# A change to a kernel

A Trainium2 kernel in raw Bass. Each change is traced through the code before it is run; then its result is given, and at the end why.

## The inputs

From the reference program:

~~~python
D_MODEL = 1024
BATCH = 1
SEQ = 2048
DEPTH = 1
DEC_BATCH = 8
DEC_SEQ = 4
PAST_LEN = 2048
PAGE_SIZE = 128
W_GROUP = D_MODEL // 4
D_MIX = 4 * W_GROUP
N_HEADS = 4
HEAD_DIM = W_GROUP // N_HEADS
N_IN_COLS = 9 * W_GROUP
CONV_A = 4
CONV_B = 3
RGLRU_C = 8.0
POOL_WINDOWS = (2, 4, 8, 16)
POOL_BUF = max(POOL_WINDOWS) - 1
POOL_GROUP = W_GROUP // len(POOL_WINDOWS)
D_FF = 4 * D_MODEL
Q_BLOCK = 128
SB_BIAS_INIT = -7.0
ALPHA = (2.0 * DEPTH) ** 0.25
BETA = (8.0 * DEPTH) ** -0.25
LN_EPS = 1e-5
kernel_name = "hybrid_parallel_heads_decode_step"
~~~

The reference program's inputs, by name, type and shape:

~~~text
x_prompt: float32 [1, 2048, 1024]
x_sample: float32 [8, 4, 1024]
cache_k: float32 [1, 160, 128, 4, 64]
cache_v: float32 [1, 160, 128, 4, 64]
state_rglru_h: float32 [1, 8, 256]
state_conv_a: float32 [1, 8, 3, 256]
state_conv_b: float32 [1, 8, 2, 256]
state_pool: float32 [1, 8, 15, 256]
page_table: int32 [8, 16]
ln_in_g: float32 [1024]
ln_in_b: float32 [1024]
w_in: float32 [1, 1024, 2304]
conv_a_w: float32 [1, 4, 256]
conv_a_b: float32 [1, 256]
lru_wa: float32 [1, 4, 64, 64]
lru_ba: float32 [1, 256]
lru_wx: float32 [1, 4, 64, 64]
lru_bx: float32 [1, 256]
lru_lambda: float32 [1, 256]
conv_b_w: float32 [1, 3, 256]
sb_bias: float32 [1, 4]
pool_w: float32 [1, 4, 64, 64]
pool_scale: float32 [1, 256]
w_out: float32 [1, 1024, 1024]
ln1_g: float32 [1, 1024]
ln1_b: float32 [1, 1024]
w_ff1: float32 [1, 1024, 4096]
w_ff2: float32 [1, 4096, 1024]
ln2_g: float32 [1, 1024]
ln2_b: float32 [1, 1024]
~~~

## The kernel

This version passes the check below. Parts that the changes do not touch are left out, as marked.

~~~python
from contextlib import ExitStack, contextmanager
import numpy as np
import concourse.bass as bass
from concourse import mybir
F32 = mybir.dt.float32
F32R = mybir.dt.float32r
I32 = mybir.dt.int32
ACT = mybir.ActivationFunctionType
ALU = mybir.AluOpType
P = 128
D = 1024
KT = D // P
SEQ = 2048
DECB, DECT = 8, 4
SMP = DECB * DECT
TOK = SEQ + SMP
BLK = 416
NB = TOK // BLK
ROW = 104
NR = BLK // ROW
NC_IN = 18
FT = 32
HF = FT // 2
NN = 8
# ... lines 25 to 35 left out
HD = 64
# ... lines 37 to 46 left out
EPS = 1e-5
# ... lines 48 to 50 left out
FAR = -1e30
XA, GA, XB, GB, GC, Q, K, V, XP = range(9)
ORDER = [(g, c) for g in (XA, GA, XB, GC, GB, XP, K, V, Q) for c in (0, 1)]
AT = {gc: n for n, gc in enumerate(ORDER)}
K0 = AT[K, 0]
# ... lines 56 to 63 stand in the diff
    return tile[:, a:a + DECB * (halo + DECT)].rearrange("p (b t) -> p b t", b=DECB)
def new_of(tile):
    return tile[:, SEQ:TOK].rearrange("p (b t) -> p b t", b=DECB)
def tile_of(t, k):
    return t[:, bass.ds(k, 1), :].rearrange("p o t -> p (o t)")
# ... lines 69 to 103 left out
SLOTS = N_UNITS + 4
SHARE = (50, 50, SLOTS - ALONE - 100)
SLOT_AT = {}
for _b, _n in enumerate(SHARE):
    for _j in range(_n):
# ... lines 109 to 114 stand in the diff
    return v, i, CHW if a < c else (i + 1) * P, a == c
def build(nc, x_all, w_all, pvec, lnp, rows2, gates_a, gates_x, poolw, sbh, sbr, masks, ident_d, ck, cv, ptab,
          st_h, st_a, st_b, st_p, y_out, kv_out, so_out):
    ctx = ExitStack()
    with ctx:
        def sb(name, shape, dt=F32, stack=ctx):
            return stack.enter_context(nc.sbuf_tensor(name, shape, dt))
        def sem(name):
            return ctx.enter_context(nc.semaphore(name))
        proj_d = nc.dram_tensor("proj_scratch", (NC_IN, P, TOK), F32, kind="Internal").ap()
        x1_d = nc.dram_tensor("x1_scratch", (KT, P, TOK), F32, kind="Internal").ap()
        y_d = nc.dram_tensor("mixed_scratch", (KT, P, TOK), F32, kind="Internal").ap()
# ... lines 127 to 129 left out
        PS = ctx.enter_context(nc.psum_tensor("PS", [P, 8, 512], F32))
        ident = sb("ident", [P, P])
        raw = sb("w_raw", [P, 2, KT * P])
        wh = sb("w_hi", [P, 2, KT * P], F32R)
        wl = sb("w_lo", [P, 2, KT * P], F32R)
        pv = sb("pv", [P, 2, NPV])
        ln_gb = sb("ln_gb", [P, 4, KT])
# ... lines 137 to 140 left out
        bn = sb("bn", [P, 4, 2, 6])
        mv = sb("mv", [P, 4, 2])
        var = sb("var", [P, 4])
        std = sb("std", [P, 4])
        rstd = sb("rstd", [P, 4])
        nmr = sb("nmr", [P, 4])
        gsel = sb("gsel", [P, 2, 3, P])
        lam = sb("lam", [P, 2, 8])
        so = sb("so", [P, 2, SO_N])
        ptb = sb("ptb", [1, DECB * NPG], I32)
        tri = sb("tri", [P, P])
# ... lines 152 to 165 stand in the diff
            MW = SEQ + BUFP + DECB * (BUFP + DECT)
            mx = [sb(f"mx{n}", [P, MW], F32, e2) for n in range(8)]
            qbd = sb("qbd", [P, 2368], F32, e2)
            kqs = sb("kqs", [P, 6, SMP], F32, e2)
            kpg = sb("kpg", [P, RING, 4, 2 * P], F32, e2)
# ... lines 171 to 175 left out
        with ExitStack() as e:
            whc = sb("w_hi_c", [P, KT * P], F32R, e)
            wlc = sb("w_lo_c", [P, KT * P], F32R, e)
            ah = sb("a_hi", [P, KT, BLK], F32R, e)
            al = sb("a_lo", [P, KT, BLK], F32R, e)
            hh = sb("h_hi", [P, KT, BLK], F32R, e)
            hl = sb("h_lo", [P, KT, BLK], F32R, e)
            acc = sb("mlp_sum", [P, KT, BLK], F32, e)
            xr = sb("x_residual", [P, KT, BLK], F32, e)
# ... lines 185 to 209 left out
                    ycs = sb("ycs", [P, 2, SMP], F32, e4)
        def w_hi(n):
            return wh[:, n % 3, :] if n % 3 < 2 else whc[:, :]
        def w_lo(n):
            return wl[:, n % 3, :] if n % 3 < 2 else wlc[:, :]
# ... lines 215 to 227 stand in the diff
        s_xc, s_gps, s_gev = sem("xc_made"), sem("gate_product_done"), sem("gate_evacuated")
        s_mxa, s_mxv = sem("mix_act_made"), sem("mix_dve_made")
        s_mst = [sem("ya_stored"), sem("yb_stored"), sem("yd_stored")]
        s_lam = sem("lambda_step")
        s_mfree = sem("mix_tiles_free")
# ... lines 233 to 257 left out
        s_xfa, s_xfd = sem("x_full_even_made"), sem("x_full_odd_made")
# ... lines 259 to 261 left out
        def wait_apart(eng, sem, value):
            eng.wait_ge(sem, value)
            eng.nop(nofuse=True)
        class Tally:
            def __init__(self, eng, sem):
                self.eng, self.sem, self.base, self.n = eng, sem, 0, 0
            def up(self, ins):
                ins.then_inc(self.sem, 1)
                self.n += 1
            def sync(self):
                wait_apart(self.eng, self.sem, self.base + self.n)
# ... lines 273 to 276 left out
            def loop(self, count, per):
                base, n = self.base, self.n
                with self.eng.Fori(0, count) as i:
                    self.base, self.n = base + n + i * per, 0
                    yield i
                    assert self.n == per, (self.n, per)
                self.base, self.n = base, n + count * per
        block = ctx.enter_context(nc.Block())
        @block.sync
        def _(sp):
            n_const = [0]
# ... lines 288 to 328 stand in the diff
                    sp.dma_start(kqs[:, 2 * n + c, :], src[t + c, :, SEQ:TOK]).then_inc(s_kqs, 16)
            sp.wait_ge(s_pt, 16)
            with sp.Fori(0, NPG // 4) as c:
                for b in range(DECB):
                    ids = [sp.value_load(ptb[0:1, bass.ds(c * 4 + (b * NPG + g), 1)], min_val=0, max_val=ck.shape[0] - 1)
                           for g in range(4)]
                    sp.wait_ge(s_ktr, c * DECB + (b + 1))
                    for g in range(4):
                        sp.dma_start(kpg[:, b % RING, g, :], ck[bass.ds(ids[g], 1)].rearrange("o p n -> p (o n)")).then_inc(
# ... lines 338 to 344 left out
            def load_weights(n):
                sp.wait_ge(s_wl, n + (NC_IN - 1))
                sp.dma_start(raw[:, n % 2, :], w_all[tile_at(n)]).then_inc(s_raw[n % 2], 16)
# ... lines 348 to 367 left out
            def load_v(v):
# ... lines 369 to 371 left out
                sp.dma_start(vst[:, :], kv_out[2 + h // 2, HD * (h % 2):HD * (h % 2) + HD, a * CHW:(a + 1) * CHW]).then_inc(s_vin2, 16)
# ... lines 373 to 384 left out
            def cols(b):
                return slice(b * BLK, (b + 1) * BLK)
            def load_x1(b):
                if b:
                    sp.wait_ge(s_fev, (b - 1) * FT + KT)
                sp.dma_start(xr[:, :, :], x1_d[:, :, cols(b)].rearrange("k p t -> p k t")).then_inc(s_x1in, 16)
            def load_y(b):
                if b:
                    sp.wait_ge(s_bt, NB * KT + b * KT)
                if b > 1:
                    sp.wait_ge(s_out, 16 * NR * (b - 1))
                for k in (0, 6):
                    w = 4 if k == 0 else 2
                    sp.dma_start(yin[:, k:k + w, :], y_d[k:k + w, :, cols(b)].rearrange("k p t -> p k t")).then_inc(s_yin, 16)
            def load_y_attention(b):
# ... lines 400 to 402 left out
                sp.dma_start(yin[:, 4:6, :], y_d[4:6, :, cols(b)].rearrange("k p t -> p k t")).then_inc(s_yin2, 16)
            def store_row(b, j):
                sp.wait_ge(s_row, b * NR + j + 1)
                sp.dma_start(y_out[b * BLK + j * ROW:b * BLK + (j + 1) * ROW], nat3[0:ROW, j, :]).then_inc(s_out, 16)
# ... lines 407 to 410 left out
            def sample_pages(m):
# ... lines 412 to 416 left out
                for g, page in enumerate(ids):
                    sp.dma_start(vpg[:, c, g, :], cv[bass.ds(page, 1)].rearrange("o p n -> p (o n)")).then_inc(s_vin[c], 16)
# ... lines 419 to 434 left out
            for n in range(N_STEPS):
# ... lines 436 to 451 left out
                if b == 3:
# ... lines 453 to 456 left out
                    if r == 44:
                        sp.wait_ge(s_yse, 4)
                        for c in range(2):
                            sp.dma_start(y_d[4 + c, :, SEQ:TOK], ycs[:, c, :]).then_inc(s_yst, 16)
            for j in range(NR):
                store_row(NB - 1, j)
# ... lines 463 to 500 stand in the diff
                pe.wait_ge(s_xc, 2 * c + (1 if what < 2 else 2))
                src = mx[2] if what < 2 else mx[5]
                for a in range(0, TOK, CHW):
                    w = min(CHW, TOK - a)
                    if mixed >= 2:
                        pe.wait_ge(s_gev, mixed - 1)
                    pe.matmul(PS[:, 6 + mixed % 2, 0:w], gsel[:, c, what, :], src[:, a:a + w], start=True, stop=True).then_inc(s_gps, 1)
# ... lines 508 to 510 left out
            def keys(c):
                for b in range(DECB + 1):
                    if b < DECB:
                        pe.wait_ge(s_kin[b % RING], c * (64 * DECB // RING) + 64 * (b // RING + 1))
                        pe.wait_ge(s_kte, c * DECB + (b + 1))
                        for h in range(2):
                            for g in range(4):
                                ins = pe.transpose(PS[:, 2 * (b % 2) + h, g * P:(g + 1) * P],
                                                   kpg[:, b % RING, g, h * P:(h + 1) * P], ident[:, :])
# ... lines 520 to 530 left out
            for c in range(2):
                pe.transpose(PS[0:SMP, 6 + c, 0:P], kqs[:, 4 + c, :], ident[:, :]).then_inc(s_vnt, 1)
            pe.wait_ge(s_qbd, 4)
            pe.sem_inc(s_ktr, RING)
            pe.sem_inc(s_kmm, 2)
            pe.sem_inc(s_sns, 1)
# ... lines 537 to 558 left out
            pe.transpose(PS[0:DECT, 5, 0:P], sS[:, PAST:PAST + DECT], ident[:, :]).then_inc(s_wtr, 1)
# ... lines 560 to 593 left out
            def weigh(v):
# ... lines 595 to 599 left out
                for j in range(4):
                    first = j * P if a == c else 0
# ... lines 602 to 644 left out
            def dense(n):
                kind, b, q, i = step_at(n)
                pe.wait_ge(s_wl, n + (NC_IN + 1))
# ... lines 648 to 652 left out
                for g, k in enumerate(order):
                    if i == 0:
                        if kind == "down":
                            pe.wait_ge(s_hl, b * FT + q * KT + k + 1)
                        elif kind == "up" and q == 0:
                            pe.wait_ge(s_xl, (NB + b) * KT + k + 1)
                        elif kind == "out" and g % 2 == 0:
                            pe.wait_ge(s_yl, b * 4 + g // 2 + 1)
                    w_h, w_l = w_hi(n)[:, k * P:(k + 1) * P], w_lo(n)[:, k * P:(k + 1) * P]
                    pe.matmul(out, w_h, mh_[:, k, :], start=(g == 0), stop=False)
                    pe.matmul(out, w_h, ml_[:, k, :], start=False, stop=False)
                    ins = pe.matmul(out, w_l, mh_[:, k, :], start=False, stop=(g == KT - 1))
# ... lines 665 to 667 left out
            def forward(src, e, j, lnb):
                for k in range(KT):
                    bank = 4 + 2 * (j % 2) + k // 4
                    ins = pe.transpose(PS[0:ROW, bank, (k % 4) * P:(k % 4 + 1) * P], src[:, k, j * ROW:(j + 1) * ROW], ident[:, :])
                ins.then_inc(s_ft, 1)
            def norm1_row(b, j):
                if j == 0:
                    pe.wait_ge(s_oev, (b + 1) * KT)
                if j >= 2:
                    pe.wait_ge(s_nat, NATB + b * NR + j - 1)
                forward(xr, 0, j, 0)
            def norm1_back(b, ks):
                for k in ks:
# ... lines 681 to 687 stand in the diff
                    ins.then_inc(s_bt, 1)
            def norm2_row(b, j):
                if j == 0:
                    pe.wait_ge(s_fev, (b + 1) * FT)
                if j >= 2:
                    pe.wait_ge(s_row, b * NR + j - 1)
# ... lines 694 to 696 left out
            for n in range(N_STEPS):
                b, r = divmod(n - KT, STEPS_B)
                if n == KT:
                    attention_paused(ALONE)
                    for j in range(NR):
                        norm1_row(0, j)
                    norm1_back(0, range(KT))
                if b >= 0:
# ... lines 705 to 715 left out
                    if b >= 1 and r == 8:
                        pe.wait_ge(s_row, b * NR)
                    if b == 3 and 8 <= r < 40:
                        sample_values(r - 8)
                if n in SLOT_AT:
                    attention(SLOT_AT[n])
                dense(n)
            for j in range(NR):
                norm2_row(NB - 1, j)
# ... lines 725 to 762 stand in the diff
                    w = min(CHW, TOK - a)
                    act.wait_ge(s_gps, n + 1)
                    act.activation(dst[:, a:a + w], PS[:, 6 + n % 2, 0:w], func, bias=bias, scale=scale).then_inc(s_gev, 1)
                    n += 1
                return n
            act.wait_ge(s_vnt, 2)
            for c in range(2):
                act.activation(vnat[:, c * P:(c + 1) * P], PS[0:SMP, 6 + c, 0:P], ACT.Copy).then_inc(s_vnat, 1)
            act.sem_inc(s_kte, 2)
            n = 0
            act.wait_ge(s_const, CONST_ALL)
            act.wait_ge(s_lam, 1)
            own.up(act.activation(lam[:, :, 1], lam[:, :, 0], ACT.Exp, scale=-1.0))
# ... lines 776 to 789 left out
            def pooled(c):
# ... lines 791 to 794 left out
                act.sem_inc(s_mxa, 1)
            def new_scores():
                act.wait_ge(s_zn, 1)
                act.activation(sS[:, PAST:PAST + DECT], PS[:, 5, 0:DECT], ACT.Sigmoid, bias=bias_h[:, NH:NH + 1], scale=HD ** -0.5)
                act.activation(nS[:, PAST:PAST + DECT], PS[:, 5, 0:DECT], ACT.Sigmoid, bias=nbias_h[:, NH:NH + 1],
                               scale=-HD ** -0.5).then_inc(s_sns, 1)
            def keys(c):
                for b in range(DECB):
                    act.wait_ge(s_ktr, c * DECB + (b + RING + 1))
                    act.wait_ge(s_kmm, c * DECB + (b + 1))
                    act.activation(kts[:, b % 2, :, :], PS[:, 2 * (b % 2):2 * (b % 2) + 2, :], ACT.Copy).then_inc(s_kte, 1)
# ... lines 806 to 808 left out
                act.activation(nS[:, own_c], PS[:, 4, :], ACT.Sigmoid, bias=nbias_h[:, NH:NH + 1], scale=-HD ** -0.5).then_inc(s_sns, 1)
# ... lines 810 to 817 left out
            for g in range(4):
                act.wait_ge(s_wtr, g + 1)
                act.activation(wtS[:, 4 * g:4 * g + 4, :].rearrange("p a b -> p (a b)"), PS[:, g, :], ACT.Copy).then_inc(s_wte, 1)
            act.wait_ge(s_wtr, 5)
            act.activation(wtN[:, :], PS[0:DECT, 5, 0:P], ACT.Copy).then_inc(s_wte, 1)
            pooled(1)
            def round_q(w):
# ... lines 825 to 827 left out
                act.activation(qs[:, w % 2, :], qst[:, :], ACT.Copy).then_inc(s_qhi, 1)
            def round_k(v):
# ... lines 830 to 832 left out
                act.activation(khl[:, v % 2, 0, :], kst[:, :], ACT.Copy).then_inc(s_khi, 1)
            def round_v(v):
# ... lines 835 to 837 left out
                act.activation(vhl[:, :, 0:HD], PS[:, 4, 0:4 * HD].rearrange("p (j d) -> p j d", d=HD), ACT.Copy).then_inc(s_vhi, 1)
            def sigmoids(t):
# ... lines 840 to 848 left out
                act.activation(nP[:, t % 6, 0:w], PS[:, 6, 0:w], ACT.Sigmoid, scale=-HD ** -0.5, bias=nbias_h[:, h:h + 1]).then_inc(s_sn, 1)
            def round_w(t):
# ... lines 851 to 855 left out
                act.activation(wth[:, 0:nj, i * P:(i + 1) * P], PS[:, 5 + 2 * (t % 2), 0:w].rearrange("p (j q) -> p j q", q=P),
                               ACT.Copy).then_inc(s_wth, 1)
            def low_part(w):
# ... lines 859 to 861 left out
                act.activation(ytm[:, :], PS[HD:P, 3, :], ACT.Copy).then_inc(s_ylow, 1)
# ... lines 863 to 875 left out
            def hi_ahead(n):
# ... lines 877 to 880 left out
                act.wait_ge(s_raw[n % 2], 16 * (NC_IN // 2 + 1 + n // 2))
                act.activation(w_hi(n), raw[:, n % 2, :], ACT.Copy).then_inc(s_wh, 1)
            def hidden(n):
# ... lines 884 to 888 left out
                act.activation(hf[:, f % 2, :], PS[:, n % 3, 0:BLK], ACT.Relu).then_inc(s_r, 1)
# ... lines 890 to 892 left out
                act.activation(hh[:, i, :], hf[:, f % 2, :], ACT.Copy).then_inc(s_hh, 1)
            def split_y(b, g):
# ... lines 895 to 901 left out
                act.activation(ah[:, k:k + 2, :], yin[:, k:k + 2, :], ACT.Copy).then_inc(s_yh, 1)
            def row_std(e):
                j = e % NR
                act.wait_ge(s_ve, NB + e + 1)
                act.activation(std[0:ROW, j:j + 1], var[0:ROW, j:j + 1], ACT.Sqrt).then_inc(s_std, 1)
            def row_norm(e, n1):
                j = e % NR
                act.wait_ge(s_nmr, NB + n1 + 1)
                bank = 4 + 2 * (j % 2)
                if j == 0:
                    act.wait_ge(s_yl, (n1 // NR + 1) * 4)
                norm(PS[0:ROW, bank:bank + 2, :].rearrange("p a b -> p (a b)"), nat3[0:ROW, j, :], j, j)
            def norm1_rows(b, js):
                e = NR * max(0, 2 * b - 1)
                for j in js:
                    row_std(e + j)
                for j in js:
                    row_norm(e + j, b * NR + j)
            def norm1_back(b, ks):
                for k in ks:
                    if k % 2 == 0:
# ... lines 923 to 931 stand in the diff
            round_q(0)
            round_k(0)
            for tau in range(ALONE):
                attention(tau)
            for g in range(4):
# ... lines 937 to 959 left out
                        norm1_back(b, (6, 7))
                    if b >= 1 and r in (1, 3, 5, 7):
                        norm2_std(b - 1, r // 2)
            for j in range(NR):
                norm2_std(NB - 1, j)
# ... lines 965 to 1020 stand in the diff
            def conv(dst, src, c, col, taps, halo, bias):
                ext = ext_of(src, halo)
                dst_s = dst[:, SEQ:TOK].rearrange("p (b t) -> p b t", b=DECB)
                for j in range(taps):
                    for d_, s_ in ((dst[:, 0:SEQ], src[:, j:j + SEQ]), (dst_s, ext[:, :, j:j + DECT])):
                        if j == 0:
                            own.up(dve.tensor_scalar(d_, s_, pv[:, c, col:col + 1], bias, ALU.mult, ALU.add))
                        else:
                            own.up(dve.scalar_tensor_tensor(out=d_, in0=s_, scalar=pv[:, c, col + j:col + j + 1], in1=d_,
                                                            op0=ALU.mult, op1=ALU.add))
                    own.sync()
            dve.wait_ge(s_const, CONST_ALL)
            op(dve.tensor_scalar(nbias_h[:, :], bias_h[:, :], -1.0, None, ALU.mult))
            L = lambda n: lam[:, :, n]
            lamv = pv[:, :, PLAM]
            op(dve.tensor_scalar(L(4), lamv, -1.0, None, ALU.mult))
            dve.tensor_tensor(L(0), lamv, L(4), ALU.max).then_inc(s_lam, 1)
            dve.wait_ge(s_act, 1)
            dve.tensor_scalar(L(2), L(1), 1.0, None, ALU.add).then_inc(s_lam, 1)
# ... lines 1040 to 1049 left out
            dve.tensor_scalar(L(7), L(5), RC / 2, None, ALU.mult).then_inc(s_lam, 1)
            op(dve.memset(qbd[:, :], 0.0))
            dve.wait_ge(s_kqs, 96)
            for h in range(NH):
                rows = slice(HD * (h % 2), HD * (h % 2) + HD)
                a = (h // 2) * P + h * DECT
                dst = qbd[rows, a:a + DECB * 272].rearrange("p (b s) -> p b s", s=272)[:, :, 0:DECT]
                dve.tensor_copy(dst, kqs[rows, h // 2, :].rearrange("p (b t) -> p b t", b=DECB)).then_inc(s_qbd, 1)
            def sample_weights():
# ... lines 1059 to 1066 left out
                dve.tensor_tensor(sS[:, :], sS[:, :], pS[:, 1:W + 1], ALU.mult).then_inc(s_ws, 1)
            for c in range(2):
# ... lines 1069 to 1071 left out
                dve.sem_inc(s_xc, 1)
# ... lines 1073 to 1093 left out
                dve.tensor_tensor(T(6), T(6), T(1), ALU.mult).then_inc(s_mxv, 1)
                dve.wait_ge(s_mxv, 2 * c + 1)
                dve.sem_inc(s_mfree, 1)
# ... lines 1097 to 1107 left out
                dve.tensor_tensor(T(4), T(4), T(2), ALU.mult).then_inc(s_mxv, 1)
                dve.wait_ge(s_mxv, 2 * c + 2)
                dve.sem_inc(s_mfree, 1)
# ... lines 1111 to 1143 left out
                dve.sem_inc(s_xc, 1)
                dve.sem_inc(s_mfree, 1)
            def round_q(w):
                dve.wait_ge(s_qhi, w + 1)
                dve.tensor_tensor(qs[HD:P, w % 2, :], qst[HD:P, :], qs[HD:P, w % 2, :].bitcast(F32), ALU.subtract).then_inc(s_qlo, 1)
            def round_k(v):
                dve.wait_ge(s_khi, v + 1)
                dve.tensor_tensor(khl[:, v % 2, 1, :], kst[:, :], khl[:, v % 2, 0, :].bitcast(F32), ALU.subtract).then_inc(s_klo, 1)
            def round_v(v):
                dve.wait_ge(s_vhi, v + 1)
                dve.tensor_tensor(vhl[:, :, HD:P], PS[:, 4, 0:4 * HD].rearrange("p (j d) -> p j d", d=HD), vhl[:, :, 0:HD].bitcast(F32),
                                  ALU.subtract).then_inc(s_vlo, 1)
# ... lines 1156 to 1162 left out
            def mult(t):
# ... lines 1164 to 1190 left out
            def lo_ahead(n):
                if n >= N_STEPS:
                    return
                dve.wait_ge(s_wh, n + (NC_IN + 1))
                dve.tensor_tensor(w_lo(n), raw[:, n % 2, :], w_hi(n).bitcast(F32), ALU.subtract).then_inc(s_wl, 1)
            def result(n):
# ... lines 1197 to 1199 left out
                if kind == "out":
                    if o == 0:
                        dve.wait_ge(s_x1in, 16 * (b + 1))
                    dve.scalar_tensor_tensor(out=xr[:, o, :], in0=xr[:, o, :], scalar=ALPHA, in1=ps, op0=ALU.mult,
                                             op1=ALU.add).then_inc(s_oev, 1)
                elif q == 0:
                    if o == 0 and b:
                        dve.wait_ge(s_ft, NR * (2 * b + 1))
                    dve.scalar_tensor_tensor(out=acc[:, o, :], in0=xr[:, o, :], scalar=ALPHA, in1=ps, op0=ALU.mult,
                                             op1=ALU.add).then_inc(s_fev, 1)
                else:
                    dve.tensor_tensor(acc[:, o, :], acc[:, o, :], ps, ALU.add).then_inc(s_fev, 1)
            def hidden_lo(n):
# ... lines 1213 to 1215 left out
                dve.tensor_tensor(hl[:, i, :], hf[:, f % 2, :], hh[:, i, :].bitcast(F32), ALU.subtract).then_inc(s_hl, 1)
            def split_y(b, g):
                k = KORD[2 * g]
                dve.wait_ge(s_yh, b * 4 + g + 1)
                dve.tensor_tensor(al[:, k:k + 2, :], yin[:, k:k + 2, :], ah[:, k:k + 2, :].bitcast(F32), ALU.subtract).then_inc(s_yl, 1)
            def row_var(e):
# ... lines 1222 to 1228 left out
                dve.tensor_scalar(var[0:ROW, j:j + 1], mv[0:ROW, j, 1:2], EPS, None, ALU.add).then_inc(s_ve, 1)
            def row_rstd(e):
                j = e % NR
                dve.wait_ge(s_std, NB + e + 1)
                op(dve.reciprocal(rstd[0:ROW, j:j + 1], std[0:ROW, j:j + 1]))
            def norm1_rows(b, js):
# ... lines 1235 to 1237 left out
                for j in js:
                    row_rstd(e + j)
                    dve.scalar_tensor_tensor(out=nmr[0:ROW, j:j + 1], in0=mv[0:ROW, j, 0:1], scalar=-1.0,
                                             in1=rstd[0:ROW, j:j + 1], op0=ALU.mult, op1=ALU.mult).then_inc(s_nmr, 1)
            def norm1_back(b, ks):
                for k in ks:
                    if k % 2:
                        dve.wait_ge(s_bt, (NB + b) * KT + k + 1)
                        dve.tensor_scalar(xr[:, k, :], PS[:, 4 + k % 4, 0:BLK], ln_gb[:, 2, k:k + 1], ln_gb[:, 3, k:k + 1],
                                          ALU.mult, ALU.add).then_inc(s_xfd, 1)
                for k in ks:
                    dve.wait_ge(s_xh, (NB + b) * KT + k + 1)
                    dve.tensor_tensor(al[:, k, :], xr[:, k, :], ah[:, k, :].bitcast(F32), ALU.subtract).then_inc(s_xl, 1)
            def norm2_row(b, j):
# ... lines 1252 to 1260 left out
                dve.scalar_tensor_tensor(out=row, in0=row, scalar=rstd[0:ROW, j:j + 1], in1=gb2[0:ROW, 1, :], op0=ALU.mult,
                                         op1=ALU.add).then_inc(s_row, 1)
            def sample_result():
                dve.wait_ge(s_vnuse, DECB)
                for h in range(NH):
                    rows = slice(HD * (h % 2), HD * (h % 2) + HD)
                    src = PS[rows, 3, 64 * (h // 2):64 * (h // 2) + DECB * 8].rearrange("p (b s) -> p b s", s=8)
                    src = src[:, :, DECT * (h % 2):DECT * (h % 2) + DECT]
                    dve.tensor_copy(ycs[rows, h // 2, :].rearrange("p (b t) -> p b t", b=DECB), src).then_inc(s_yse, 1)
# ... lines 1270 to 1309 left out
            for j in range(NR):
                norm2_row(NB - 1, j)
        @block.gpsimd
        def _(pool):
            own = Tally(pool, s_pool)
# ... lines 1315 to 1322 stand in the diff
                for dst, t in ((mx[0][:, BUFA:BUFA + SEQ], XA), (mx[1][:, 0:SEQ], GA)):
                    pool.dma_start(dst, proj_d[AT[t, c], :, 0:SEQ]).then_inc(s_mld[0], 16)
                pool.dma_start(ext_of(mx[0], BUFA)[:, :, BUFA:], new_of(proj_d[AT[XA, c]])).then_inc(s_mld[0], 16)
                pool.dma_start(ext_of(mx[0], BUFA)[:, :, 0:BUFA], st_a[c]).then_inc(s_mld[0], 16)
                pool.dma_start(mx[1][:, SEQ:TOK], proj_d[AT[GA, c], :, SEQ:TOK]).then_inc(s_mld[0], 16)
                pool.dma_start(hs[:, c, :], st_h[c]).then_inc(s_mld[0], 16)
                pool.wait_ge(s_mxv, 2 * c + 1)
                pool.dma_start(y_d[0 + c], mx[6][:, 0:TOK]).then_inc(s_mst[0], 16)
                pool.wait_ge(s_mfree, 3 * c + 1)
                pool.dma_start(mx[0][:, 0:TOK], proj_d[AT[XB, c]]).then_inc(s_mld[1], 16)
                pool.dma_start(mx[1][:, 0:TOK], proj_d[AT[GC, c]]).then_inc(s_mld[1], 16)
                pool.dma_start(mx[2][:, 0:TOK], proj_d[AT[GB, c]]).then_inc(s_mld[1], 16)
                pool.dma_start(ext_of(mx[3], BUFB)[:, :, 0:BUFB], st_b[c]).then_inc(s_mld[1], 16)
                pool.wait_ge(s_mxv, 2 * c + 2)
                pool.dma_start(y_d[2 + c], mx[4][:, 0:TOK]).then_inc(s_mst[1], 16)
                pool.wait_ge(s_mfree, 3 * c + 2)
                pool.dma_start(mx[0][:, BUFP:BUFP + SEQ], proj_d[AT[XP, c], :, 0:SEQ]).then_inc(s_mld[2], 16)
                pool.dma_start(ext_of(mx[0], BUFP)[:, :, BUFP:], new_of(proj_d[AT[XP, c]])).then_inc(s_mld[2], 16)
                pool.dma_start(ext_of(mx[0], BUFP)[:, :, 0:BUFP], st_p[c]).then_inc(s_mld[2], 16)
                pool.wait_ge(s_mxa, c + 1)
                pool.dma_start(y_d[6 + c], mx[6][:, 0:TOK]).then_inc(s_mst[2], 16)
# ... lines 1344 to 1361 left out
def kernel(**inputs):
# ... lines 1363 to 1370 left out
    w_all = np.concatenate([w_in, w_o, w_1[:NN]] + iteration)
# ... lines 1372 to 1418 left out
~~~

## The check

Each version is built for the chip and then run in the instruction-level simulator with its race detector on. The run must end, and the outputs must be finite and agree with the reference within bounds. A version can fail by a data race, a semaphore race, a deadlock, NaN or inf, wrong values, a read of memory that it has not written, or a refusal by the build. The simulator fills memory that was never written with NaN and refuses most reads of bytes that still belong to an earlier tile.

## Change 1, to the kernel above

~~~diff
--- before.py
+++ after.py
@@ -56,8 +56,8 @@
 PCW, PCB, PBA, PBX, PLAM, PBW, PSC, PINV, NPV = 0, 4, 5, 6, 7, 8, 11, 12, 13
 SO_H, SO_A, SO_B, SO_P = 0, 1 + DECB, 1 + DECB + BUFA * (1 + DECB), 1 + DECB + (BUFA + BUFB) * (1 + DECB)
 SO_N = (1 + DECB) * (1 + BUFA + BUFB + BUFP)
-NAT0 = NR
-NATB = NAT0 + NR * NB
+NATB = NR * NB
+XFB = NB * KT // 2
 CONST_ALL = 16 * 18
 def ext_of(tile, halo):
     a = SEQ + halo
@@ -109,6 +109,15 @@
         SLOT_AT[base_of(_b) + 8 + _j] = ALONE + sum(SHARE[:_b]) + _j
 KORD = (0, 1, 2, 3, 6, 7, 4, 5)
 NEED = (4, 8, 12, 16, 16)
+GRP = 4
+P_STEPS = [(p, b) for b in range(NB) for p in range(GRP)] + [(p, b) for p in range(GRP, NC_IN) for b in range(NB)]
+N_P = len(P_STEPS)
+STG = 4
+STORES = [16 * len(range(u, N_P, STG)) for u in range(STG)]
+def p_slot(p):
+    return (p + 2) % 4
+def last_p_step(p):
+    return max(j for j, (q, b) in enumerate(P_STEPS) if q == p)
 def unit(t):
     v, i = divmod(t, 4)
     c, h, a = SETS[v]
@@ -152,14 +161,28 @@
         above = sb("above_diagonal", [P, P], F32R)
         ident_r = sb("ident_r", [P, P], F32R)
         with ExitStack() as e1:
-            xh = sb("x_hi", [P, KT, TOK], F32R, e1)
-            xl = sb("x_lo", [P, KT, TOK], F32R, e1)
+            whp = sb("w_hi_p", [P, 2, KT * P], F32R, e1)
+            wlp = sb("w_lo_p", [P, 2, KT * P], F32R, e1)
+            xha = sb("x_hi", [P, NB - 1, KT, BLK], F32R, e1)
+            xla = sb("x_lo", [P, NB - 1, KT, BLK], F32R, e1)
+            rows_a = sb("rows_a", [P, NR, D], F32, e1)
+            xf = sb("x_full", [P, 4, BLK], F32, e1)
+            stage = sb("stage", [P, STG, BLK], F32, e1)
             with ExitStack() as e:
-                xin = sb("xin", [P, NR, D], F32, e)
-                nat1 = sb("nat1", [P, NR, D], F32, e)
-                t1 = sb("t1", [P, KT, BLK], F32, e)
+                xhb = sb("x_hi_last", [P, KT, BLK], F32R, e)
+                xlb = sb("x_lo_last", [P, KT, BLK], F32R, e)
             with ExitStack() as e:
-                stage = sb("stage", [P, 2, TOK], F32, e)
+                rows_b = sb("rows_b", [P, NR, D], F32, e)
+        def x_hi(b):
+            return xha[:, b, :, :] if b < NB - 1 else xhb[:, :, :]
+        def x_lo(b):
+            return xla[:, b, :, :] if b < NB - 1 else xlb[:, :, :]
+        def x_rows(b):
+            return rows_b if b % 2 else rows_a
+        def wp_hi(p):
+            return wh[:, p_slot(p), :] if p_slot(p) < 2 else whp[:, p_slot(p) - 2, :]
+        def wp_lo(p):
+            return wl[:, p_slot(p), :] if p_slot(p) < 2 else wlp[:, p_slot(p) - 2, :]
         with ExitStack() as e2:
             wtS = sb("wtS", [P, NPG, P], F32, e2)
             wtN = sb("wtN", [DECT, P], F32, e2)
@@ -215,13 +238,13 @@
         s_const = sem("const_in")
         s_raw = [sem("raw_in0"), sem("raw_in1")]
         s_wh, s_wl = sem("w_hi_made"), sem("w_lo_made")
-        s_xin, s_t1st = sem("xin_in"), sem("x1_stored")
+        s_xin, s_t1st = [sem("xin_in_a"), sem("xin_in_b")], [sem("x1_stored_a"), sem("x1_stored_b")]
         s_ve, s_std, s_nmr = sem("var_made"), sem("std_made"), sem("nmr_made")
         s_nat = sem("tile_normalised")
         s_bt = sem("back_transposed")
-        s_xh, s_xf, s_xl = sem("x_hi_made"), sem("x_full_made"), sem("x_lo_made")
-        s_grp, s_ev1 = sem("proj_group_done"), sem("proj_evacuated")
-        s_stg = [sem("stage_stored0"), sem("stage_stored1")]
+        s_xh, s_xl = sem("x_hi_made"), sem("x_lo_made")
+        s_pst, s_ev1 = sem("proj_step_done"), sem("proj_evacuated")
+        s_stg = [sem(f"stage_stored{n}") for n in range(STG)]
         s_act, s_dve, s_pool = sem("act_own"), sem("dve_own"), sem("pool_own")
         s_mld = [sem("mix_loaded_a"), sem("mix_loaded_b"), sem("mix_loaded_d")]
         s_mzero = sem("mix_halo_zeroed")
@@ -288,41 +311,69 @@
             def const(dst, src):
                 sp.dma_start(dst, src).then_inc(s_const, 16)
                 n_const[0] += 16
-            def load_raw(slot, tile):
-                sp.dma_start(raw[:, slot, :], w_all[bass.ds(tile, 1)].rearrange("o p n -> p (o n)")).then_inc(
-                    s_raw[slot], 16)
-            sp.sem_inc(s_nat, NAT0)
+            def load_raw(p):
+                if p >= 2:
+                    sp.wait_ge(s_wl, p - 1)
+                sp.dma_start(raw[:, p % 2, :], w_all[p]).then_inc(s_raw[p % 2], 16)
+            def load_rows(b):
+                if b >= 2:
+                    sp.wait_ge(s_bt, (b - 1) * KT)
+                for j in range(NR):
+                    at = b * BLK + j * ROW
+                    sp.dma_start(x_rows(b)[0:ROW, j, :], x_all[at:at + ROW]).then_inc(s_xin[b % 2], 16)
+            def store_x1(b, k):
+                sp.wait_ge(s_xfa, b * 4 + k // 2 + 1)
+                sp.wait_ge(s_xfd, b * 4 + k // 2 + 1)
+                sp.dma_start(x1_d[k:k + 2, :, b * BLK:(b + 1) * BLK].rearrange("k p t -> p k t"), xf[:, k % 4:k % 4 + 2, :]).then_inc(s_t1st[k // 2 % 2], 16)
+            def store_stage(j):
+                p, b = P_STEPS[j]
+                dst = kv_out[p - K0] if K0 <= p < K0 + 4 else proj_d[p]
+                sp.wait_ge(s_ev1, j + 1)
+                sp.dma_start(dst[:, b * BLK:(b + 1) * BLK], stage[:, j % STG, :]).then_inc(s_stg[j % STG], 16)
             const(ident[:, :], ident_d)
             const(ln_gb[:, :, :], lnp)
-            load_raw(0, 0)
-            load_raw(1, 1)
-            with sp.Fori(0, NB) as b:
-                sp.wait_ge(s_nat, b * NR + NAT0)
-                sp.dma_start(xin[0:ROW], x_all[bass.ds(b * BLK, BLK)].rearrange("(j p) d -> p j d", p=ROW)).then_inc(
-                    s_xin, 16)
+            load_rows(0)
+            load_raw(0)
+            load_raw(1)
+            load_rows(1)
+            load_raw(2)
+            load_raw(3)
             const(pv[:, :, :], pvec)
             const(mask[:, :], masks)
             const(bias_h[:, 0:NH], sbh)
             const(bias_h[:, NH:NH + 1], sbr)
+            for b in range(NB):
+                store_x1(b, 0)
+                if b:
+                    store_stage(b * GRP - 4)
+                    store_stage(b * GRP - 3)
+                store_x1(b, 2)
+                if b:
+                    store_stage(b * GRP - 2)
+                store_x1(b, 4)
+                store_x1(b, 6)
+                if b + 2 < NB:
+                    load_rows(b + 2)
+                if b == 0:
+                    load_raw(4)
+                    load_raw(5)
+                if b:
+                    store_stage(b * GRP - 1)
             sp.wait_ge(s_mzero, 1)
             for c in range(2):
                 for n, src in enumerate((gates_a, gates_x, poolw)):
                     for h in range(2):
                         const(gsel[HD * h:HD * h + HD, c, n, HD * h:HD * h + HD], src[2 * c + h])
             assert n_const[0] == CONST_ALL
-            def proj_steps(first, last, dst):
-                with sp.Fori(first // 2, last // 2) as i:
-                    for u in range(2):
-                        sp.wait_ge(s_wl, i * 2 + (u + 1))
-                        load_raw(u, i * 2 + (u + 2))
-                        sp.wait_ge(s_ev1, i * 10 + (5 * u + 10))
-                        sp.dma_start(dst[bass.ds(i * 2 + (u - (first if dst is kv_out else 0)), 1)].rearrange(
-                            "o p t -> p (o t)"), stage[:, u, :]).then_inc(s_stg[u], 16)
-            proj_steps(0, K0, proj_d)
-            proj_steps(K0, K0 + 4, kv_out)
-            proj_steps(K0 + 4, NC_IN, proj_d)
-            for u in range(2):
-                sp.wait_ge(s_stg[u], 16 * (NC_IN // 2) + 16)
+            for j in range((NB - 1) * GRP, N_P):
+                p, b = P_STEPS[j]
+                store_stage(j)
+                if b == NB - 1 and p + 6 < NC_IN + 2:
+                    load_raw(p + 6)
+            for u in range(STG):
+                sp.wait_ge(s_stg[u], STORES[u])
+            for m in s_t1st:
+                sp.wait_ge(m, 16 * NB * 2)
             sp.dma_start(ptb[:, :], ptab).then_inc(s_pt, 16)
             for c in range(2):
                 for n, (src, t) in enumerate(((proj_d, AT[Q, 0]), (kv_out, 0), (kv_out, 2))):
@@ -463,38 +514,42 @@
             sp.wait_ge(s_out, 16 * NR * NB)
         @block.tensor
         def _(pe):
-            def back(b, base, nat, ks=range(KT)):
-                for k in ks:
-                    if k >= 4:
-                        pe.wait_ge(s_xf, b * KT + (base + k - 3))
-                    for j in range(NR):
-                        ins = pe.transpose(PS[:, 4 + k % 4, j * ROW:(j + 1) * ROW], nat[0:ROW, j, k * P:(k + 1) * P],
-                                           ident[0:ROW, 0:ROW])
-                    ins.then_inc(s_bt, 1)
-            def step(slot, out, moving, first, last):
+            def turn_back(b, k):
+                if k == 0:
+                    pe.wait_ge(s_nat, NR * (b + 1))
+                if k >= 4 or b:
+                    pe.wait_ge(s_xfd if k % 2 else s_xfa, b * 4 + (k - 4) // 2 + 1)
+                for j in range(NR):
+                    ins = pe.transpose(PS[:, 4 + k % 4, j * ROW:(j + 1) * ROW], x_rows(b)[0:ROW, j, k * P:(k + 1) * P],
+                                       ident[0:ROW, 0:ROW])
+                ins.then_inc(s_bt, 1)
+            def project(j):
+                p, b = P_STEPS[j]
+                pe.wait_ge(s_wl, p + 1)
+                if j >= 3:
+                    pe.wait_ge(s_ev1, j - 2)
+                out = PS[:, j % 3, 0:BLK]
                 for k in range(KT):
-                    mh, ml = moving(k)
-                    w_h, w_l = wh[:, slot, k * P:(k + 1) * P], wl[:, slot, k * P:(k + 1) * P]
-                    pe.matmul(out, w_h, mh, start=(first and k == 0), stop=False)
-                    pe.matmul(out, w_h, ml, start=False, stop=False)
-                    ins = pe.matmul(out, w_l, mh, start=False, stop=(last and k == KT - 1))
-                return ins
+                    if p == 0:
+                        pe.wait_ge(s_xl, b * KT + k + 1)
+                    w_h, w_l = wp_hi(p)[:, k * P:(k + 1) * P], wp_lo(p)[:, k * P:(k + 1) * P]
+                    pe.matmul(out, w_h, x_hi(b)[:, k, :], start=(k == 0), stop=False)
+                    pe.matmul(out, w_h, x_lo(b)[:, k, :], start=False, stop=False)
+                    ins = pe.matmul(out, w_l, x_hi(b)[:, k, :], start=False, stop=(k == KT - 1))
+                ins.then_inc(s_pst, 1)
             pe.wait_ge(s_const, 32)
-            with pe.Fori(0, NB) as b:
-                pe.wait_ge(s_nat, b * NR + (NAT0 + NR))
-                back(b, 0, nat1)
-            pe.wait_ge(s_xh, NB * KT)
-            pe.wait_ge(s_xl, NB * KT)
-            with pe.Fori(0, NC_IN // 2) as i:
-                for u in range(2):
-                    pe.wait_ge(s_wh, i * 2 + (u + 1))
-                    pe.wait_ge(s_wl, i * 2 + (u + 1))
-                    for b in range(NB):
-                        pe.wait_ge(s_ev1, i * 10 + (5 * u + b + 1))
-                        cols = slice(b * BLK, (b + 1) * BLK)
-                        step(u, PS[:, b, 0:BLK], lambda k: (xh[:, k, cols], xl[:, k, cols]), True, True).then_inc(s_grp, 1)
+            for k in range(KT):
+                turn_back(0, k)
+            for b in range(NB):
+                for p in range(GRP):
+                    if b + 1 < NB and p >= 2:
+                        for k in range(4 * p - 8, 4 * p - 4):
+                            turn_back(b + 1, k)
+                    project(b * GRP + p)
+            for j in range(NB * GRP, N_P):
+                project(j)
             pe.wait_ge(s_const, CONST_ALL)
-            pe.wait_ge(s_ev1, NB * NC_IN + NB)
+            pe.wait_ge(s_ev1, N_P)
             mixed = 0
             def mixer_product(c, what):
                 nonlocal mixed
@@ -681,7 +736,7 @@
                     if k == 0:
                         pe.wait_ge(s_nat, NATB + b * NR + NR)
                     if k >= 4:
-                        pe.wait_ge(s_xfd if k % 2 else s_xfa, b * 4 + (k - 4) // 2 + 1)
+                        pe.wait_ge(s_xfd if k % 2 else s_xfa, XFB + b * 4 + (k - 4) // 2 + 1)
                     for j in range(NR):
                         ins = pe.transpose(PS[:, 4 + k % 4, j * ROW:(j + 1) * ROW], nat3[0:ROW, j, k * P:(k + 1) * P],
                                            ident[0:ROW, 0:ROW])
@@ -725,38 +780,68 @@
         @block.scalar
         def _(act):
             own = Tally(act, s_act)
-            def split_hi(slot, uses):
-                act.wait_ge(s_raw[slot], uses * 16)
-                act.activation(wh[:, slot, :], raw[:, slot, :], ACT.Copy).then_inc(s_wh, 1)
+            def split_hi(p):
+                act.wait_ge(s_raw[p % 2], 16 * (p // 2 + 1))
+                if p >= 4:
+                    act.wait_ge(s_pst, last_p_step(p - 4) + 1)
+                act.activation(wp_hi(p), raw[:, p % 2, :], ACT.Copy).then_inc(s_wh, 1)
             def norm(src, dst, j, col):
                 act.activation(dst, src, ACT.Identity, bias=nmr[0:ROW, col:col + 1], scale=rstd[0:ROW, col:col + 1]).then_inc(s_nat, 1)
-            def back_hi(b, base, full, hi, ks=range(KT)):
-                for k in ks:
-                    wait_apart(act, s_xf, b * KT + (base + k + 1))
-                    act.activation(hi(k), full[:, k, :], ACT.Copy).then_inc(s_xh, 1)
-            act.wait_ge(s_const, 32)
-            split_hi(0, 1)
-            split_hi(1, 1)
-            with act.Fori(0, NB) as b:
+            def block_std(b):
                 act.wait_ge(s_ve, b + 1)
                 act.activation(std[0:ROW, :], var[0:ROW, :], ACT.Sqrt).then_inc(s_std, 1)
+            def block_norm(b):
                 act.wait_ge(s_nmr, b + 1)
                 for j in range(NR):
-                    norm(xin[0:ROW, j, :], nat1[0:ROW, j, :], j, j)
-                back_hi(b, 0, t1, lambda k: xh[:, k, bass.ds(b * BLK, BLK)])
-                act.wait_ge(s_xf, b * KT + KT)
-                act.dma_start(x1_d[:, :, bass.ds(b * BLK, BLK)].rearrange("k p t -> p k t"), t1[:, :, :]).then_inc(s_t1st, 16)
-            act.sem_inc(s_ev1, 5)
-            act.sem_inc(s_stg[0], 16)
-            act.sem_inc(s_stg[1], 16)
-            act.wait_ge(s_t1st, 16 * NB + 16)
-            with act.Fori(0, NC_IN // 2) as i:
-                for u in range(2):
-                    act.wait_ge(s_stg[u], i * 16 + 16)
-                    for b in range(NB):
-                        act.wait_ge(s_grp, i * 10 + (5 * u + b + 1))
-                        act.activation(stage[:, u, b * BLK:(b + 1) * BLK], PS[:, b, 0:BLK], ACT.Copy).then_inc(s_ev1, 1)
-                    split_hi(u, i + 2)
+                    norm(x_rows(b)[0:ROW, j, :], x_rows(b)[0:ROW, j, :], j, j)
+            def block_back(b, ks):
+                for k in ks:
+                    if k % 2 == 0:
+                        q = b * 4 + k // 2
+                        act.wait_ge(s_bt, b * KT + k + 1)
+                        if q >= 2:
+                            act.wait_ge(s_t1st[q % 2], 16 * (q // 2))
+                            act.wait_ge(s_xl, b * KT + k - 3)
+                        act.activation(xf[:, k % 4, :], PS[:, 4 + k % 4, 0:BLK], ACT.Identity, bias=ln_gb[:, 1, k:k + 1],
+                                       scale=ln_gb[:, 0, k:k + 1]).then_inc(s_xfa, 1)
+                        wait_apart(act, s_xfa, b * 4 + k // 2 + 1)
+                    else:
+                        act.wait_ge(s_xfd, b * 4 + k // 2 + 1)
+                    act.activation(x_hi(b)[:, k, :], xf[:, k % 4, :], ACT.Copy).then_inc(s_xh, 1)
+            def put_out(j):
+                act.wait_ge(s_pst, j + 1)
+                if j >= STG:
+                    act.wait_ge(s_stg[j % STG], 16 * (j // STG))
+                act.activation(stage[:, j % STG, :], PS[:, j % 3, 0:BLK], ACT.Copy).then_inc(s_ev1, 1)
+            act.wait_ge(s_const, 32)
+            block_std(0)
+            block_norm(0)
+            split_hi(0)
+            split_hi(1)
+            block_std(1)
+            for b in range(NB):
+                j = (b - 1) * GRP
+                if b:
+                    put_out(j)
+                    put_out(j + 1)
+                block_back(b, range(4))
+                if b:
+                    put_out(j + 2)
+                block_back(b, range(4, KT))
+                if b == 0:
+                    split_hi(2)
+                    split_hi(3)
+                if b + 1 < NB:
+                    block_norm(b + 1)
+                if b + 2 < NB:
+                    block_std(b + 2)
+                if b:
+                    put_out(j + 3)
+            for j in range((NB - 1) * GRP, N_P):
+                p, b = P_STEPS[j]
+                put_out(j)
+                if b == NB - 1 and p + 4 < NC_IN + 2:
+                    split_hi(p + 4)
             def gates(n0, c, dst, func, bias, scale=1.0):
                 n = n0
                 for a in range(0, TOK, CHW):
@@ -923,9 +1008,9 @@
                         act.wait_ge(s_bt, (NB + b) * KT + k + 1)
                         act.activation(xr[:, k, :], PS[:, 4 + k % 4, 0:BLK], ACT.Identity, bias=ln_gb[:, 3, k:k + 1],
                                        scale=ln_gb[:, 2, k:k + 1]).then_inc(s_xfa, 1)
-                        wait_apart(act, s_xfa, b * 4 + k // 2 + 1)
+                        wait_apart(act, s_xfa, XFB + b * 4 + k // 2 + 1)
                     else:
-                        act.wait_ge(s_xfd, b * 4 + k // 2 + 1)
+                        act.wait_ge(s_xfd, XFB + b * 4 + k // 2 + 1)
                     act.activation(ah[:, k, :], xr[:, k, :], ACT.Copy).then_inc(s_xh, 1)
             def norm2_std(b, j):
                 row_std(NR * min(2 * b + 2, 2 * NB - 1) + j)
@@ -965,56 +1050,73 @@
         @block.vector
         def _(dve):
             own = Tally(dve, s_dve)
-            def split_lo(slot, n_hi):
-                dve.wait_ge(s_wh, n_hi)
-                dve.tensor_tensor(wl[:, slot, :], raw[:, slot, :], wh[:, slot, :].bitcast(F32), ALU.subtract).then_inc(s_wl, 1)
-            def moments(srcs, width, seq):
-                for j, src in enumerate(srcs):
+            def split_lo(p):
+                dve.wait_ge(s_wh, p + 1)
+                dve.tensor_tensor(wp_lo(p), raw[:, p % 2, :], wp_hi(p).bitcast(F32), ALU.subtract).then_inc(s_wl, 1)
+            def block_var(b):
+                dve.wait_ge(s_xin[b % 2], 16 * NR * (b // 2 + 1))
+                for j in range(NR):
                     for h in range(2):
-                        ins = dve.bn_stats(bn[0:ROW, j, h, :], src[:, h * 512:(h + 1) * 512])
+                        ins = dve.bn_stats(bn[0:ROW, j, h, :], x_rows(b)[0:ROW, j, h * 512:(h + 1) * 512])
                 own.up(ins)
                 own.sync()
-                for j in range(width):
+                if b:
+                    dve.wait_ge(s_nmr, b)
+                for j in range(NR):
                     ins = dve.bn_aggr(mv[0:ROW, j, :], bn[0:ROW, j, :, :])
                 own.up(ins)
                 own.sync()
-                dve.tensor_scalar(var[0:ROW, 0:width], mv[0:ROW, 0:width, 1], EPS, None, ALU.add).then_inc(s_ve, 1)
-                dve.wait_ge(s_std, seq + 1)
-                own.up(dve.reciprocal(rstd[0:ROW, 0:width], std[0:ROW, 0:width]))
+                if b:
+                    dve.wait_ge(s_std, b)
+                dve.tensor_scalar(var[0:ROW, :], mv[0:ROW, :, 1], EPS, None, ALU.add).then_inc(s_ve, 1)
+            def block_nmr(b):
+                dve.wait_ge(s_std, b + 1)
+                if b:
+                    dve.wait_ge(s_nat, NR * b)
+                own.up(dve.reciprocal(rstd[0:ROW, :], std[0:ROW, :]))
                 own.sync()
-                dve.scalar_tensor_tensor(out=nmr[0:ROW, 0:width], in0=mv[0:ROW, 0:width, 0], scalar=-1.0,
-                                         in1=rstd[0:ROW, 0:width], op0=ALU.mult, op1=ALU.mult).then_inc(s_nmr, 1)
-            def back_lo(b, base, full, hi, lo, which, ks=range(KT)):
-                ks = list(ks)
-                for n in range(len(ks) + 1):
-                    if n < len(ks):
-                        k = ks[n]
-                        dve.wait_ge(s_bt, b * KT + (base + k + 1))
-                        dve.tensor_scalar(full(k), PS[:, 4 + k % 4, 0:BLK], ln_gb[:, which, k:k + 1], ln_gb[:, which + 1, k:k + 1],
-                                          ALU.mult, ALU.add).then_inc(s_xf, 1)
-                    if n:
-                        k = ks[n - 1]
-                        dve.wait_ge(s_xf, b * KT + (base + k + 1))
-                        dve.wait_ge(s_xh, b * KT + (base + k + 1))
-                        dve.tensor_tensor(lo(k), full(k), hi(k).bitcast(F32), ALU.subtract).then_inc(s_xl, 1)
+                dve.scalar_tensor_tensor(out=nmr[0:ROW, :], in0=mv[0:ROW, :, 0], scalar=-1.0, in1=rstd[0:ROW, :], op0=ALU.mult,
+                                         op1=ALU.mult).then_inc(s_nmr, 1)
+            def block_back(b, ks):
+                for k in ks:
+                    if k % 2:
+                        q = b * 4 + k // 2
+                        dve.wait_ge(s_bt, b * KT + k + 1)
+                        if q >= 2:
+                            dve.wait_ge(s_t1st[q % 2], 16 * (q // 2))
+                            dve.wait_ge(s_xh, b * KT + k - 3)
+                        dve.tensor_scalar(xf[:, k % 4, :], PS[:, 4 + k % 4, 0:BLK], ln_gb[:, 0, k:k + 1], ln_gb[:, 1, k:k + 1],
+                                          ALU.mult, ALU.add).then_inc(s_xfd, 1)
+                        for d in (k - 1, k):
+                            dve.wait_ge(s_xh, b * KT + d + 1)
+                            dve.tensor_tensor(x_lo(b)[:, d, :], xf[:, d % 4, :], x_hi(b)[:, d, :].bitcast(F32), ALU.subtract).then_inc(s_xl, 1)
             dve.memset(gsel[:, :, :, :], 0.0).then_inc(s_mzero, 1)
             dve.wait_ge(s_tri, 1)
             dve.tensor_copy(above[:, :], tri[:, :])
-            dve.sem_inc(s_t1st, 16)
             dve.wait_ge(s_const, 32)
             dve.tensor_copy(ident_r[:, :], ident[:, :]).then_inc(s_sel, 1)
-            split_lo(0, 1)
-            split_lo(1, 2)
-            with own.loop(NB, 3) as b:
-                dve.wait_ge(s_xin, b * 16 + 16)
-                moments([xin[0:ROW, j, :] for j in range(NR)], NR, b)
-                dve.wait_ge(s_t1st, b * 16 + 16)
-                cols = bass.ds(b * BLK, BLK)
-                back_lo(b, 0, lambda k: t1[:, k, :], lambda k: xh[:, k, cols], lambda k: xl[:, k, cols], 0)
-            with dve.Fori(0, NC_IN // 2) as i:
-                for u in range(2):
-                    dve.wait_ge(s_grp, i * 10 + (5 * u + 5))
-                    split_lo(u, i * 2 + (u + 3))
+            block_var(0)
+            block_nmr(0)
+            split_lo(0)
+            split_lo(1)
+            block_var(1)
+            for b in range(NB):
+                block_back(b, range(4))
+                if b + 1 < NB:
+                    block_nmr(b + 1)
+                block_back(b, range(4, KT))
+                if b == 0:
+                    split_lo(2)
+                    split_lo(3)
+                if b + 2 < NB:
+                    block_var(b + 2)
+            for p in range(GRP, NC_IN + 2):
+                split_lo(p)
+            dve.wait_ge(s_pst, N_P)
+            for u in range(STG):
+                dve.wait_ge(s_stg[u], STORES[u])
+            for m in s_t1st:
+                dve.wait_ge(m, 16 * NB * 2)
             def op(ins):
                 own.up(ins)
                 own.sync()
@@ -1315,8 +1417,8 @@
             own.op(pool.memset(tri[:, :], 0.0))
             pool.affine_select(out=tri[:, :], in_=tri[:, :], compare_op=ALU.is_gt, fill=FAR, base=0, pattern=[[-1, P]],
                                channel_multiplier=1).then_inc(s_tri, 1)
-            for u in range(2):
-                pool.wait_ge(s_stg[u], 16 * (NC_IN // 2) + 16)
+            for u in range(STG):
+                pool.wait_ge(s_stg[u], STORES[u])
             for c in range(2):
                 if c:
                     pool.wait_ge(s_mfree, 3 * c)
~~~

### Trace

1. Hunks in order.
- Constants: `NAT0` goes, `NATB = NR * NB` (20), new `XFB = 20`.
- `P_STEPS`, `STG = 4`, `STORES`, `p_slot`, `last_p_step`.
- SBUF: `whp`, `wlp`, `xha`, `xla`, `rows_a`, `xf`, `stage`, with `xhb`/`xlb` sharing bytes with `rows_b`.
- Semaphores: `s_xin` and `s_t1st` become pairs, `s_stg` four, `s_pst` replaces `s_grp`, `s_xf` goes.
- SP: unrolled loads, x1 stores, stage stores, final waits.
- PE: `turn_back` on banks 4 to 7, `project` on banks 0 to 2.
- ACT, DVE: block functions, `put_out`, `split_hi`/`split_lo`; later `s_xfa`/`s_xfd` waits shifted by `XFB`.
- Pool: waits on four `STORES`.

2. Space from the start of `e1`: `whp` 8192, `wlp` 8192, `xha` 4·8·416·4 = 53248, `xla` 53248, `rows_a` 16384, `xf` 6656, `stage` 6656, sum 152576. The larger tail is `xhb`+`xlb` = 26624, total 179200. The old peak was 133120 + 16384 + 16384 + 13312 = 179200. The peak is identical, so it fits.

3. Counts. `P_STEPS` has 20 + 14·5 = 90 entries. `STORES` is 16·(23, 23, 22, 22). `s_nat` gets 4 per block, 20 in all, equal to `NATB`. `s_bt`, `s_xh`, `s_xl` get 40 = `NB * KT`. `s_xfa` and `s_xfd` get 20 each = `XFB`. `s_ve`, `s_std`, `s_nmr` get 5 = `NB`. Later bases agree.

4. Weights. Loads: 0 to 5 by hand, then `load_raw(p + 6)` for p = 0..13 gives 6..19. Splits: 0 to 3, then 4..19. Slots: p=0 is 2, p=1 is 3, p=2 is 0, p=18 is 0, p=19 is 1, matching `w_hi(0)` and `w_hi(1)`. Does `split_hi(4)` overwrite weights in use? It waits `s_pst` >= `last_p_step(0) + 1` = 17, after the last product of p=0. `split_lo(4)` follows through `s_wh`. For p=18 the previous holder is 14, last step 74, wait 75. `raw` is reloaded only at `s_wl >= p - 1`, which follows both readers of p-2. Each parity gets 10 loads; `hi_ahead(2)` expects 16·11 after its own. Consistent.

5. Row buffers. `load_rows(2)` waits `s_bt >= 8`, so block 0's transposes have read `rows_a`. `s_xin[0]` reaches 64, 128, 192 for b = 0, 2, 4; the waits are 16·4·(b//2+1). ACT normalises in place after `s_nmr`, which follows DVE's reads, and PE reads after `s_nat`. Does `xhb` strike live `rows_b`? Its first write is ACT at b=4, k=0, after `s_bt >= 33`; PE matmuls and transposes complete in program order, so block 3's 32 are finished. `xlb` follows through `s_xh`. No block-5 load exists.

6. Statistics. `bn_aggr` for b waits `s_nmr >= b`, var waits `s_std >= b`, so old `mv` and `var` are read. `std` for b is written after `s_ve >= b+1`, which follows nmr(b-1) and its reciprocal. `rstd`/`nmr` for b wait `s_nat >= 4b`. Within DVE, each read-after-write has `own.sync()`, which is needed since the Trainium skill's VectorE page warns that the drain does not make it safe.

7. `xf` slots. Block 1, k=4, q=6: ACT waits `s_t1st[0] >= 48`, the stores q=0,2,4, and q=4 used slots 0 and 1. It also waits `s_xl >= 9`, DVE's read of k=0. DVE at k=5 waits the same store and `s_xh >= 10`, ACT's read of k=1; DVE's own earlier read is covered by the `s_xfd` → `s_xh` chain at k=3. At b=4, k=6, q=19: `s_t1st[1] >= 144`, nine stores. A store q+2 needs both writers past store q, so increments cannot mix. ACT reads its own even slot after `wait_apart`, and DVE reads its own odd slot after the `s_xfd` → `s_xh` chain.

8. PSUM banks. `turn_back(0, 4)` waits `s_xfa >= 1`; `turn_back(1, 0)` waits 4-2+1 = 3, the evacuation of block 0 k=4; `turn_back(1, 3)` waits `s_xfd >= 4`, that is k=7. `project(3)` waits `s_ev1 >= 1`, `project(89)` waits 87, step 86, same bank 2. Two engines never meet in a bank. 416 fp32 columns fit one bank, and each step opens with `start`.

9. Stage slots. `put_out(4)` waits `s_stg[0] >= 16`, store 0; `put_out(89)` waits `s_stg[1] >= 352`, 22 stores. Each store waits `s_ev1 >= j + 1`. Correct.

10. Deadlock, first trips. SP issues both row loads before `load_raw(2)` waits `s_wl >= 1`. DVE gets there after nmr(0), needing only block 0. PE: eight transposes, `project(0)`, `project(1)`, then `turn_back(1, 0)` waits `s_nat >= 8`. ACT reaches norm(1) after block_back(0) and `split_hi(3)`, whose raw load is already issued. `turn_back(1, 4)` needs `s_xfa >= 5`: ACT first does `put_out(0)`, `put_out(1)`, both projected. `put_out(2)` needs `project(2)`, ahead of that turn. `project(3)` needs only `s_ev1 >= 1`.

11. Middle and last trips. Act loop 2 does put_out(4), put_out(5), needing `project(5)`, which needs `s_ev1 >= 3`, made in act loop 1. SP loop 2 waits `s_xfa >= 9` before `store_stage(4)`; nothing in ACT before k=4 needs stage 4. `block_var(4)` at DVE loop 2 waits rows issued in SP loop 2 after `store_x1(2, 6)`. Final part: `split_hi(6)` at j=18 needs `load_raw(6)` at SP j=16, needing `s_wl >= 5`, from `split_hi(4)` at j=16. `project(20)` needs `s_wl >= 5`, already on its way. No cycle.

12. Constants. Can `s_const >= 32` be met by later loads? `pv` is issued after `load_raw(3)`, which waits `s_wl >= 2`, and DVE gives that only after its own 32 wait. So ident and ln_gb have landed. The total is 2+4+12 = 18.

13. Handover. DVE and SP wait all `STORES`, and `s_t1st` for 160 each (10 stores). ACT's first write is after `s_vnt`, whose transpose reads `kqs`, loaded by SP after those waits. Pool waits only `STORES`: are x1 stores q=18, 19 still reading `xf` when Pool fills `mx`? `xf` lies at 139264 to 145920. `mx[0]` starts at 8192+512 = 8704, and with rows of 2215·4 = 8860 bytes `mx[7]` ends at about 79600. No overlap. PE's reads of `xha`/`xla` under `mx` end before step 89 is evacuated, which `STORES` covers. `hs` is also filled at that point, and its allocation line is left out. Everything else Pool writes comes after `s_mxv`, hence after DVE's waits.

14. Later phase. `norm1_back` on PE and ACT adds 20 to the waits, matching step 3. DVE's part there waits only `s_xh` and `s_bt`, whose bases are unchanged.

15. Weighing: no count, bank or slot fails. The riskiest new access is the Pool fill without an `s_t1st` wait; for `mx` the offsets (79600 against 139264) close it, and only the unseen place of `hs` stays open. Next is `xhb` over `rows_b`, closed by `act.wait_ge(s_bt, b * KT + k + 1)`. The forecast is a pass.

Verdict before the run: it passes the check (chance of passing: 86 in 100).

### Result

The version passed the check. It also gave the right result on a Trainium2 chip.

## Why change 1 passed

A near version deadlocked:

~~~text
DeadlockException: Deadlock detected!
simulate(): machine quiescent with 52 timeline(s) still parked — deadlock:
  core 0 I-19866: parked on SemWait { wait: SyncWait { sync_type: semaphore, id: 101, ant_name: Some("raw_in0"), wait_mode: sem_ge_imm, wait_value: Some(64), wait_reg: None }, receive_overhead_ns: 4 }
  core 0 I-203: parked on SemWait { wait: SyncWait { sync_type: semaphore, id: 117, ant_name: Some("proj_evacuated"), wait_mode: sem_ge_imm, wait_value: Some(20), wait_reg: None }, receive_overhead_ns: 0 }
[cut]
~~~

From that version to this one:

~~~diff
--- before.py
+++ after.py
@@ -369,6 +369,6 @@
                 p, b = P_STEPS[j]
                 store_stage(j)
-                if p >= GRP and b == 1 and p + 2 < NC_IN + 2:
-                    load_raw(p + 2)
+                if b == NB - 1 and p + 6 < NC_IN + 2:
+                    load_raw(p + 6)
             for u in range(STG):
                 sp.wait_ge(s_stg[u], STORES[u])
~~~

It holds because raw tile 6 is requested before ACT needs it. ACT runs `split_hi(6)` right after `put_out(18)`, waiting for `s_raw[0]` at `16 * (6 // 2 + 1)` = 64. Tiles 0, 2 and 4 give only 48.

In this version `if b == NB - 1 and p + 6 < NC_IN + 2:` lets SP issue `load_raw(6)` after `store_stage(16)`, which needs `s_ev1` at 17. `load_raw(6)` itself waits for `s_wl` at 5, supplied through `split_hi(4)`, which ACT issues after `put_out(16)`. No wait in that chain depends on `split_hi(6)`.

The near version used `p >= GRP and b == 1` with `load_raw(p + 2)`, so tile 6 came only after `store_stage(21)`. SP must first pass `store_stage(19)`, which waits for `s_ev1` at 20. ACT, stopped in `split_hi(6)`, has raised it only to 19. The message matches: `raw_in0` waits for 64 and `proj_evacuated` for 20. I-203 is likely SP at `store_stage(19)`; PE's wait in `project(22)` has the same value, so the value alone does not pin which.

The deciding rule comes from the code: a load must not stand, in its queue, behind a wait that the load's consumer can release only after it has that load. The message agrees with the cycle.

The trace in hindsight. The forecast was right. Step 11 decided it: "`split_hi(6)` at j=18 needs `load_raw(6)` at SP j=16, needing `s_wl >= 5`". That is the exact chain the near version breaks.

Step 10 is false in "eight transposes": eight `turn_back` calls issue four each, so 32 transposes and eight `s_bt` increments. The schedule it draws is unchanged. Its "`project(3)` needs only `s_ev1 >= 1`" is also too narrow: `project(3)` first waits for `s_wl` at 4, which DVE raises in `split_lo(3)` after `split_hi(3)`, so no cycle arises.

Step 13 left `hs` open because its allocation is left out; the pass shows no conflict reported by the simulator there, and the right result on the chip shows no visible harm, though neither gives its address. The step's `mx` offsets also use `NPG`, whose definition is left out, though the `wtS` copies cover 16 entries.

To carry over. When a change moves prefetches within an unrolled in-order queue, take the first prefetch after the hand-issued ones and check that every wait ahead of it can be met before its consumer blocks.
